# A change to a kernel

A Trainium2 kernel in raw Bass for eight cores. Each change is traced through the code before it is run; then its result is given, and at the end why.

## The inputs

From the reference program:

~~~python
D_MODEL = 1024
BATCH = 8
SEQ = 2048
DEPTH = 1
DEC_BATCH = 128
DEC_SEQ = 1
PAST_LEN = 16384
PAGE_SIZE = 128
N_META = 16
D_CONV = D_MODEL
CONV_A_W = 3
D_RNN = D_MODEL
N_RNN_HEADS = 16
RNN_HEAD_DIM = D_RNN // N_RNN_HEADS
CONV_B_W = 4
RG_C = 8.0
D_FF = 2816
D_IN = 3 * D_CONV + 2 * D_RNN + 2 * D_MODEL
EPS = 1e-6
kernel_name = "hybrid_shortconv_rglru_macaron_step"
def setup_inputs(seed: int = 0) -> dict:
    key = jax.random.key(seed)
    ks = iter(jax.random.split(key, 40))
    f32 = jnp.float32
    def nrm(shape, scale):
        return jax.random.normal(next(ks), shape, f32) * scale
    def gain(shape):
        return 1.0 + 0.05 * jax.random.normal(next(ks), shape, f32)
    L = DEPTH
    ac = jax.random.uniform(next(ks), (L, D_RNN), f32, 0.9, 0.999)
    a0 = ac ** (1.0 / RG_C)
    lam = jnp.log(a0) - jnp.log1p(-a0)
    return {
        'x_prompt': nrm((BATCH, SEQ, D_MODEL), 1.0),
        'x_sample': nrm((DEC_BATCH, DEC_SEQ, D_MODEL), 1.0),
        'state_conv_a': nrm((L, DEC_BATCH, CONV_A_W - 1, D_CONV), 1.0),
        'state_conv_b': nrm((L, DEC_BATCH, CONV_B_W - 1, D_RNN), 1.0),
        'state_rglru': nrm((L, DEC_BATCH, D_RNN), 0.5),
        'meta_tokens': nrm((N_META, D_MODEL), 1.0),
        'g_ffn1_pre': gain((L, D_MODEL)),
        'g_ffn1_post': gain((L, D_MODEL)),
        'w_ffn1_gate': nrm((L, D_MODEL, D_FF), D_MODEL ** -0.5),
        'w_ffn1_up': nrm((L, D_MODEL, D_FF), D_MODEL ** -0.5),
        'w_ffn1_down': nrm((L, D_FF, D_MODEL), D_FF ** -0.5),
        'g_mix_pre': gain((L, D_MODEL)),
        'g_mix_post': gain((L, D_MODEL)),
        'w_in': nrm((L, D_MODEL, D_IN), D_MODEL ** -0.5),
        'conv_a_w': nrm((L, CONV_A_W, D_CONV), CONV_A_W ** -0.5),
        'w_out_a': nrm((L, D_CONV, D_MODEL), D_CONV ** -0.5),
        'conv_b_w': nrm((L, CONV_B_W, D_RNN), CONV_B_W ** -0.5),
        'conv_b_b': nrm((L, D_RNN), 0.02),
        'w_rg_r': nrm((L, N_RNN_HEADS, RNN_HEAD_DIM, RNN_HEAD_DIM), RNN_HEAD_DIM ** -0.5),
        'b_rg_r': nrm((L, D_RNN), 0.02),
        'w_rg_i': nrm((L, N_RNN_HEADS, RNN_HEAD_DIM, RNN_HEAD_DIM), RNN_HEAD_DIM ** -0.5),
        'b_rg_i': nrm((L, D_RNN), 0.02),
        'rg_lambda': lam,
        'w_out_b': nrm((L, D_RNN, D_MODEL), D_RNN ** -0.5),
        'w_o': nrm((L, D_MODEL, D_MODEL), D_MODEL ** -0.5),
        'g_ffn2_pre': gain((L, D_MODEL)),
        'g_ffn2_post': gain((L, D_MODEL)),
        'w_ffn2_gate': nrm((L, D_MODEL, D_FF), D_MODEL ** -0.5),
        'w_ffn2_up': nrm((L, D_MODEL, D_FF), D_MODEL ** -0.5),
        'w_ffn2_down': nrm((L, D_FF, D_MODEL), D_FF ** -0.5),
    }
~~~

## The kernel

This version passes the check below. Parts that the changes do not touch are left out, as marked.

~~~python
from contextlib import ExitStack
import numpy as np
import concourse.bass as bass
import concourse.mybir as mybir
from concourse.bass_utils import run_bass_kernel_spmd
F32 = mybir.dt.float32
BF16 = mybir.dt.bfloat16
AF = mybir.ActivationFunctionType
ALU = mybir.AluOpType
NCORES = 8
D = 1024
KC = 8
DFF = 2816
HC = 22
NMETA = 16
SEQ = 2048
NSEQ = NMETA + SEQ
NSAMP = 16
NTOK = NSEQ + NSAMP
EPS = 1e-6
RG_C = 8.0
NPV = 17
NST_IN = 96
NST_OUT = 104
NS = 348
STREAMS = [(0, 348, 0), (348, 348, 0), (696, 346, 0), (1042, 346, 0), (1388, 346, 0), (1734, 330, 16)]
NTILE = 3
RING = 31744
RBLK = 256
LAG = 22528
LAG_START = 8192
NWSEM = 12
def _unit_list():
    u = []
    for i in range(11):
        u.append(("GU1", i, 4096))
    for i in range(8):
        u.append(("DN1", i, 2816))
    for i in range(8):
        u.append(("MA", i, 4096))
    for i in range(2):
        u.append(("MG", i, 4096))
    for i in range(8):
        u.append(("MO", i, 4096))
    for i in range(2):
        u.append(("WO", i, 4096))
    for i in range(11):
        u.append(("GU2", i, 4096))
    for i in range(8):
        u.append(("DN2", i, 2816))
    return u
UNIT_LIST = _unit_list()
UNIT_OFF = []
# ... lines 54 to 57 left out
WTOT = _o
NUNITS = len(UNIT_LIST)
def _fm(w, cols):
    kc = w.shape[0] // 128
# ... lines 62 to 65 left out
    for (kind, i, n), off in zip(UNIT_LIST, UNIT_OFF):
# ... lines 67 to 71 left out
        elif kind in ("DN1", "DN2"):
# ... lines 73 to 93 left out
SYNC_LAT = 0.12
ACT_TBL_COST = 1.3
WINDOW = 64
PE_EPS = 0.15
DMA_RATE = 175e3
class Bank:
    def __init__(self):
        self.at = None
        self.ops = []
class PS:
    def __init__(self, bank, n):
        self.bank = bank
        self.n = n
        self.shape = (128, n)
class Op:
    def __init__(self, idx, eng, fn, deps, dur, kind, semkey=None, tbl=None, issue=0.0, xfer=0.0, bank=None):
        self.idx = idx
        self.eng = eng
        self.fn = fn
        self.deps = deps
        self.dur = dur
        self.kind = kind
        self.semkey = semkey
        self.tbl = tbl
        self.issue = issue
        self.xfer = xfer
        self.bank = bank
        self.tag = None
        self.users = []
        self.done = False
        self.qprev = None
        self.qusers = []
        self.nwait = 0
        self.ready = 0.0
        self.start = 0.0
        self.end = 0.0
        self.pos = 0
        self.count = 0
class Sched:
    ENGS = ("pe", "act", "dve", "pool", "sp")
    def __init__(self):
        self.ops = []
        self.last_write = {}
        self.readers = {}
        self.last_dma_on_queue = {}
        self.tag = None
    def _deps(self, reads, writes):
        deps = set()
        for r in reads:
            w = self.last_write.get(r)
            if w is not None:
                deps.add(w)
        for w_ in writes:
            w = self.last_write.get(w_)
            if w is not None:
                deps.add(w)
            deps.update(self.readers.get(w_, ()))
        return deps
    def _commit(self, idx, reads, writes):
        for w in writes:
            self.last_write[w] = idx
# ... lines 155 to 157 left out
        for k in list(writes) + list(reads):
            if isinstance(k, Bank):
                k.ops.append(idx)
    def op(self, engname, fn, reads=(), writes=(), dur=0.5, tbl=None):
        deps = self._deps(reads, writes)
        bank = None
        if engname == "pe":
            for w in writes:
                if isinstance(w, Bank):
                    bank = w
        o = Op(len(self.ops), engname, fn, deps, dur, "c", tbl=tbl, bank=bank)
        o.tag = self.tag
        self.ops.append(o)
        self._commit(o.idx, reads, writes)
        return o.idx
    def dma(self, engname, semkey, fn, nbytes, reads=(), writes=(), extra_deps=()):
        deps = self._deps(reads, writes)
        deps.update(extra_deps)
        issue = 0.7 if engname == "pool" else 0.1
        o = Op(len(self.ops), engname, fn, deps, 2.0, "d", semkey=semkey, issue=issue, xfer=nbytes / DMA_RATE)
        o.qprev = self.last_dma_on_queue.get(engname)
        self.ops.append(o)
        self.last_dma_on_queue[engname] = o.idx
        self._commit(o.idx, reads, writes)
        return o.idx
# ... lines 183 to 186 left out
    def finalize(self):
        ops = self.ops
        for o in ops:
            o.nwait = len(o.deps)
            for d in o.deps:
                ops[d].users.append(o.idx)
# ... lines 193 to 196 left out
        heads = {e: 0 for e in self.ENGS}
        t_free = {e: 0.0 for e in self.ENGS}
        t_dma = 0.0
        cur_tbl = None
        banks = [None] * 8
        order = {e: [] for e in self.ENGS}
        remaining = len(ops)
        def bank_free():
            best = None
            for b in range(8):
                ref = banks[b]
                t = 0.0
                if ref is not None:
                    if not all(ops[i].done for i in ref.ops):
                        continue
                    t = max(ops[i].end for i in ref.ops) + SYNC_LAT
                if best is None or t < best[0]:
                    best = (t, b)
            return best
        def switches(tbl):
            if tbl is None or cur_tbl is None or tbl == cur_tbl:
                return False
            return not (tbl == "tanh" and cur_tbl in ("silu", "gelu"))
        while remaining:
            best = None
            fb = bank_free()
# ... lines 223 to 266 left out
            else:
                o.end = st + o.dur
                t_free[o.eng] = o.end
                if o.eng == "act" and o.tbl is not None:
                    if o.tbl != "tanh":
                        cur_tbl = o.tbl
                    elif cur_tbl not in ("silu", "gelu"):
                        cur_tbl = "silu"
            o.done = True
            order[o.eng].append(o)
            remaining -= 1
# ... lines 278 to 302 left out
        for e in self.ENGS:
            waited = {}
            lst = []
            for o in order[e]:
# ... lines 307 to 320 left out
                for k, v in need.items():
                    if waited.get(k, 0) < v:
                        waits.append((k, v))
                        waited[k] = v
# ... lines 325 to 333 left out
class Stm:
    def __init__(self, sig):
        self.sig = sig
        self.lane = sig % 2
        self.xb = sig % 3
        self.tok0, self.nq, self.nsamp = STREAMS[sig]
        self.n = self.nq + self.nsamp
        self.last = sig == len(STREAMS) - 1
def build_program():
    nc = bass.Bass("TRN2", target_bir_lowering=False)
    xin = nc.dram_tensor("xin", [128, KC * NTOK], F32, kind="ExternalInput").ap()
    stin = nc.dram_tensor("stin", [128, KC * NST_IN], F32, kind="ExternalInput").ap()
    par_d = nc.dram_tensor("par", [128, NPV * 8], F32, kind="ExternalInput").ap()
    wall = nc.dram_tensor("wall", [128, WTOT], F32, kind="ExternalInput").ap()
    wrg_d = nc.dram_tensor("wrg", [128, 2048], F32, kind="ExternalInput").ap()
    yout = nc.dram_tensor("yout", [128, KC * NTOK], F32, kind="ExternalOutput").ap()
    stout = nc.dram_tensor("stout", [128, KC * NST_OUT], F32, kind="ExternalOutput").ap()
    S = Sched()
    with ExitStack() as ctx:
        def sb(name, shape, dt):
            return ctx.enter_context(nc.sbuf_tensor(name, shape, dt))
        NSET = 2
        xs = sb("xs", [128, 3, KC, NS], F32)
        hy = sb("hy", [128, 2, KC * NS], F32)
        big = sb("big", [128, 2, HC * NS], BF16)
        wring = sb("wring", [128, RING], BF16)
        wrgs = sb("wrgs", [128, 2048], BF16)
        par = sb("par_sb", [128, NPV * 8], F32)
        dpar = sb("dpar", [128, 7 * 8], F32)
        ones = sb("ones", [128, 128], BF16)
        cst = sb("cstcol", [128, 2], F32)
        sqb = sb("sqb", [128, 2, 2, NS], BF16)
        sqp = sb("sqp", [128, 2, NS], BF16)
        rstd = sb("rstd", [128, 2, NS], F32)
        rpre = sb("rpre", [128, 2, NS], F32)
        sgb = sb("sgb", [128, 2, 4, NS], F32)
        stT = sb("stT", [128, KC, NST_IN], F32)
        SO = sb("SO", [128, KC, NST_OUT], F32)
        CAR = sb("CAR", [128, KC, 2, 3], F32)
        CARH = sb("CARH", [128, KC], F32)
        XB = sb("XB", [128, NSET, 2, NS + 4], F32)
        cbb = sb("cbb", [128, NSET, NS], F32)
        cbh = sb("cbh", [128, NSET, NS], BF16)
        B1 = sb("B1", [128, NSET, NS], F32)
        B2 = sb("B2", [128, NSET, NS], F32)
        B3 = sb("B3", [128, NSET, NS], F32)
        A2 = sb("A2", [128, NSET, NS], F32)
        P = ctx.enter_context(nc.psum_tensor("P", [128, 8, 512], F32))
        semnames = (["pe", "act", "dve", "pool", "sp", "cpar", "cst", "crg", "so"] +
                    [f"x0p{i}" for i in range(4)] + [f"x{i}" for i in range(3)] +
                    [f"y{i}" for i in range(3)] + [f"yl{i}" for i in range(4)] +
                    [f"w{i}" for i in range(NWSEM)])
        sems = {n: ctx.enter_context(nc.semaphore(n)) for n in semnames}
        HALF = KC * NS // 2
        y32 = [hy[:, s, :].rearrange("p (k t) -> p k t", k=KC) for s in range(2)]
        hbf = [hy[:, s, 0:HALF].bitcast(BF16).rearrange("p (k t) -> p k t", k=KC) for s in range(2)]
        mgbf = [hy[:, s, HALF:2 * HALF].bitcast(BF16).rearrange("p (k t) -> p k t", k=KC) for s in range(2)]
        hid = [big[:, s, :].rearrange("p (k t) -> p k t", k=HC) for s in range(2)]
        m32 = [big[:, s, 0:2 * KC * NS].bitcast(F32).rearrange("p (k t) -> p k t", k=KC) for s in range(2)]
        def R_h(kc, l): return ("hy", kc, l)
        def R_mg(kc, l): return ("hy", 8 + kc, l)
        def R_y32(oc, l): return [("hy", 2 * oc, l), ("hy", 2 * oc + 1, l)]
        def R_hid(hc, l): return ("big", hc, l)
        def R_ya(kc, l): return ("big", kc, l)
        def R_yb(kc, l): return ("big", 8 + kc, l)
        def R_m32(oc, l): return [("big", 2 * oc, l), ("big", 2 * oc + 1, l)]
        def R_xs(kc, sm): return ("xs", sm.xb, kc)
        def pcol(vi, kc):
            return par[:, vi * 8 + kc:vi * 8 + kc + 1]
        def dcol(vi, kc):
            return dpar[:, vi * 8 + kc:vi * 8 + kc + 1]
        def at(x):
            return P[:, x.bank.at, 0:x.n] if isinstance(x, PS) else x
        def rk(x):
            return [x.bank] if isinstance(x, PS) else []
        def fsz(ap):
            n = 1
            for d in ap.shape[1:]:
                n *= d
            return n
        def mm_group(bank, n, lhs_list, rhs_list, reads, start=True, stop=True):
            nk = len(lhs_list)
            def fn(e):
                out = P[:, bank.at, 0:n]
                ins = None
                for k in range(nk):
                    ins = e.matmul(out, lhs_list[k], rhs_list[k],
                                   start=(start and k == 0), stop=(stop and k == nk - 1))
                return ins
            S.op("pe", fn, reads=reads, writes=[bank], dur=nk * (n / 2400.0 + 0.003))
            return PS(bank, n)
        TBL = {AF.Silu: "silu", AF.Gelu_apprx_tanh: "gelu", AF.Exp: "lnexp", AF.Ln: "lnexp", AF.Tanh: "tanh"}
        def act(out, in_, func, reads, writes, bias=None, scale=None):
            kw = {}
            if bias is not None:
                kw["bias"] = bias
            if scale is not None:
                kw["scale"] = scale
            nptr = sum(1 for v in (bias, scale) if v is not None and not isinstance(v, (int, float)))
            return S.op("act", lambda e: e.activation(out=out, in_=at(in_), func=func, **kw),
                        reads=list(reads) + rk(in_), writes=writes, tbl=TBL.get(func),
                        dur=0.165 + (0.0 if isinstance(in_, PS) else 0.03) + 0.093 * nptr + fsz(out) * 0.00083)
        def vdur(out, nsrc):
            return (0.15 + fsz(out) / 960.0) if nsrc >= 2 else (0.19 + fsz(out) / 1800.0)
        def tt(out, in0, in1, op, reads, writes):
            return S.op("dve", lambda e: e.tensor_tensor(out=out, in0=at(in0), in1=at(in1), op=op),
                        reads=list(reads) + rk(in0) + rk(in1), writes=writes, dur=vdur(out, 2))
        def ts(out, in0, s1, s2, op0, op1, reads, writes):
            kw = {} if op1 is None else {"op1": op1}
            return S.op("dve", lambda e: e.tensor_scalar(out=out, in0=in0, scalar1=s1, scalar2=s2, op0=op0, **kw),
                        reads=reads, writes=writes, dur=vdur(out, 1) + (0.05 if op1 is not None else 0.0))
        def stt(out, in0, scalar, in1, op0, op1, reads, writes):
            return S.op("dve", lambda e: e.scalar_tensor_tensor(out=out, in0=at(in0), scalar=scalar, in1=at(in1),
                                                                op0=op0, op1=op1),
                        reads=list(reads) + rk(in0) + rk(in1), writes=writes, dur=vdur(out, 2) + 0.04)
        def scan(out, d0, d1, init, reads, writes):
            return S.op("dve", lambda e: e.tensor_tensor_scan(out=out, data0=d0, data1=d1, initial=init,
                                                              op0=ALU.mult, op1=ALU.add),
                        reads=reads, writes=writes, dur=0.2 + fsz(out) * 0.0021)
        def cp(out, in_, reads, writes):
            return S.op("dve", lambda e: e.tensor_copy(out=out, in_=in_), reads=reads, writes=writes,
                        dur=0.16 + fsz(out) / 1800.0)
        S.op("dve", lambda e: e.memset(ones[:, :], 1.0 / D), writes=["ones"], dur=0.1)
        S.op("dve", lambda e: e.memset(CAR[:, :, :, :], 0.0), writes=[("CAR", j) for j in range(KC)], dur=0.1)
        S.op("dve", lambda e: e.memset(CARH[:, :], 0.0), writes=[("CARH", j) for j in range(KC)], dur=0.1)
        S.op("dve", lambda e: e.memset(SO[:, :, 102:104], 0.0), writes=["SO_c"], dur=0.1)
        def blk(ap, tok0, n):
            return ap[:, KC * tok0:KC * (tok0 + n)].rearrange("p (k t) -> p k t", k=KC)
        def load_stream(sm, parts=1, extra=()):
# ... lines 463 to 473 left out
        def store_stream(sm, parts=1):
# ... lines 475 to 484 left out
        NU = NUNITS * NTILE
        def wkeys(u0, n):
            return [("w", b) for b in range(u0 // RBLK, (u0 + n + RBLK - 1) // RBLK)]
# ... lines 488 to 506 left out
        def ring_retire(g):
            ring["live"] = [x for x in ring["live"] if x[2] != g]
        SM = [Stm(i) for i in range(len(STREAMS))]
        def norm_stats(sm, pre):
            l, n = sm.lane, sm.n
            bank = Bank()
            ps = None
            for kc in range(KC):
                qb = kc % 2
                sq = sqp[:, qb, 0:n] if pre else sqb[:, l, qb, 0:n]
                key = ("sqp", qb) if pre else ("sqb", l, qb)
                act(sq, xs[:, sm.xb, kc, 0:n], AF.Square, [R_xs(kc, sm)], [key])
                ps = mm_group(bank, n, [ones[:, :]], [sq], reads=[key, "ones"],
                              start=(kc == 0), stop=(kc == KC - 1))
            rms_finish(ps, sm, rpre if pre else rstd, "rpre" if pre else "rstd")
        def rms_finish(ps, sm, buf, nm):
            l = sm.lane
            rv, key = buf[:, l, 0:sm.n], (nm, l)
            act(rv, ps, AF.Ln, [], [key], bias=EPS)
            act(rv, rv, AF.Exp, [key], [key], scale=-0.5)
        def norm_apply(sm, gvi, pre):
            l, n = sm.lane, sm.n
            rv, key = (rpre[:, l, 0:n], ("rpre", l)) if pre else (rstd[:, l, 0:n], ("rstd", l))
            for kc in range(KC):
                stt(hbf[l][:, kc, 0:n], xs[:, sm.xb, kc, 0:n], pcol(gvi, kc), rv,
                    ALU.mult, ALU.mult, [R_xs(kc, sm), key, "par"], [R_h(kc, l)])
        def evac_with_stats(ps, bS, sm, oc, dst32, dst_res, gain_col, pre_scale):
            l, n = sm.lane, sm.n
            qb = oc % 2
            sq = sqb[:, l, qb, 0:n]
            act(sq, ps, AF.Square, [], [("sqb", l, qb)], scale=pre_scale)
            act(dst32[l][:, oc, 0:n], ps, AF.Identity, DP_ALL, dst_res(oc, l), scale=gain_col)
            def stats():
                return mm_group(bS, n, [ones[:, :]], [sq], reads=[("sqb", l, qb), "ones"],
                                start=(oc == 0), stop=(oc == KC - 1))
            return stats
        def post_norm_residual(sm, ps, src32, src_res):
            l, n = sm.lane, sm.n
            rms_finish(ps, sm, rstd, "rstd")
            rb = rstd[:, l, 0:n].unsqueeze(1).broadcast_to([128, 2, n])
            for o2 in range(0, KC, 2):
                yv = src32[l][:, o2:o2 + 2, 0:n]
                yk = src_res(o2, l) + src_res(o2 + 1, l)
                xv = xs[:, sm.xb, o2:o2 + 2, 0:n]
                xk = [R_xs(o2, sm), R_xs(o2 + 1, sm)]
                tt(yv, yv, rb, ALU.mult, yk + [("rstd", l)], yk)
                tt(xv, xv, yv, ALU.add, xk + yk, xk)
        LS = [{"bS": None, "pend": None} for _ in range(2)]
        def wv(wp, off, kc_n, cols):
            return wring[:, wp + off:wp + off + kc_n * cols].rearrange("p (k c) -> p k c", k=kc_n)
        def u_gu(sm, u, wp, rk_w):
# ... lines 558 to 570 left out
        def u_dn(sm, oc, wp, rk_w, ghalf):
            l, n = sm.lane, sm.n
            L = LS[l]
# ... lines 574 to 585 left out
        def u_wo(sm, u, wp, rk_w):
            l, n = sm.lane, sm.n
            L = LS[l]
# ... lines 589 to 592 left out
            for bb in range(4):
                oc = 4 * u + bb
                pY = mm_group(Bank(), n, [wo[:, k, bb * 128:(bb + 1) * 128] for k in range(KC)],
                              [mgbf[l][:, k, 0:n] for k in range(KC)],
                              [R_mg(k, l) for k in range(KC)] + rk_w)
                if L["pend"] is not None:
                    L["pend"]()
                gcol = pcol(3, oc) if l == 0 else dcol(6, oc)
                L["pend"] = evac_with_stats(pY, L["bS"], sm, oc, m32, R_m32, gcol, 1.0 if l == 0 else 0.5)
            if u == 1:
                post_norm_residual(sm, L["pend"](), m32, R_m32)
        def u_ma(sm, j, wp, rk_w):
            l, n, nq = sm.lane, sm.n, sm.nq
            q = j % NSET
            w4 = wring[:, wp:wp + 4096].rearrange("p (s k c) -> p s k c", s=4, k=KC)
            rhs = [hbf[l][:, k, 0:n] for k in range(KC)]
            rd = [R_h(k, l) for k in range(KC)] + rk_w
            def grp(sidx):
                return mm_group(Bank(), n, [w4[:, sidx, k, :] for k in range(KC)], rhs, rd)
            p_bx = grp(3)
            p_ac = grp(1)
            p_ax = grp(2)
            p_ab = grp(0)
            kA, kB, kH = ("xa", q), ("xbv", q), ("xh", q)
            xa = XB[:, q, 0, :]
            xb = XB[:, q, 1, :]
            cp(XB[:, q, :, 1:4], CAR[:, j, :, :], [("CAR", j)], [kH])
            act(xb[:, 4:4 + n], p_bx, AF.Identity, [], [kB])
            act(xa[:, 4:4 + n], p_ac, AF.Identity, [], [kA])
            cbk = ("cb", q)
            cv = cbb[:, q, 0:nq]
            ts(cv, xb[:, 1:1 + nq], pcol(9, j), pcol(13, j), ALU.mult, ALU.add, [kB, kH, "par"], [cbk])
            tt(xa[:, 4:4 + n], p_ax, xa[:, 4:4 + n], ALU.mult, [kA], [kA])
            for k in (1, 2, 3):
                stt(cv, xb[:, 1 + k:1 + k + nq], pcol(9 + k, j), cv, ALU.mult, ALU.add, [kB, kH, cbk, "par"], [cbk])
            if sm.nsamp:
                cs = cbb[:, q, nq:n]
                ts(cs, stT[:, j, 32:48], pcol(9, j), pcol(13, j), ALU.mult, ALU.add, ["stT", cbk, "par"], [cbk])
                stt(cs, stT[:, j, 48:64], pcol(10, j), cs, ALU.mult, ALU.add, ["stT", cbk, "par"], [cbk])
                stt(cs, stT[:, j, 64:80], pcol(11, j), cs, ALU.mult, ALU.add, ["stT", cbk, "par"], [cbk])
                stt(cs, xb[:, 4 + nq:4 + n], pcol(12, j), cs, ALU.mult, ALU.add, [kB, cbk, "par"], [cbk])
            act(cbh[:, q, 0:n], cbb[:, q, 0:n], AF.Identity, [cbk], [("cbh", q)])
            p_zr = mm_group(Bank(), n, [wrgs[:, j * 128:(j + 1) * 128]], [cbh[:, q, 0:n]], [("cbh", q), "wrgs"])
            p_zi = mm_group(Bank(), n, [wrgs[:, 1024 + j * 128:1024 + (j + 1) * 128]], [cbh[:, q, 0:n]],
                            [("cbh", q), "wrgs"])
            K1, K2, K3 = ("B1", q), ("B2", q), ("B3", q)
            b1, b2, b3 = B1[:, q, 0:n], B2[:, q, 0:n], B3[:, q, 0:n]
            act(b1, p_zr, AF.Exp, DP_ALL, [K1], scale=-1.0, bias=dcol(0, j))
            act(b2, p_zi, AF.Exp, DP_ALL, [K2], scale=-1.0, bias=dcol(1, j))
            act(b1, b1, AF.Ln, [K1], [K1], bias=1.0)
            act(b1, b1, AF.Exp, [K1], [K1], scale=-1.0)
            act(b3, b1, AF.Exp, [K1] + DP_ALL, [K3], scale=dcol(2, j))
            act(b1, b1, AF.Exp, [K1] + DP_ALL, [K1], scale=dcol(5, j))
            act(b1, b1, AF.Ln, [K1], [K1], bias=1.0, scale=-1.0)
            act(b2, b2, AF.Ln, [K2], [K2], bias=1.0)
            stt(b1, b1, 0.5, b2, ALU.mult, ALU.subtract, [K1, K2], [K1])
            act(b1, b1, AF.Exp, [K1], [K1])
            a2k = ("A2", q)
            av = A2[:, q, 0:nq]
            ts(av, xa[:, 2:2 + nq], pcol(6, j), None, ALU.mult, None, [kA, kH, "par"], [a2k])
            stt(av, xa[:, 3:3 + nq], pcol(7, j), av, ALU.mult, ALU.add, [kA, kH, a2k, "par"], [a2k])
            stt(av, xa[:, 4:4 + nq], pcol(8, j), av, ALU.mult, ALU.add, [kA, a2k, "par"], [a2k])
            if sm.nsamp:
                as_ = A2[:, q, nq:n]
                ts(as_, stT[:, j, 0:16], pcol(6, j), None, ALU.mult, None, ["stT", a2k, "par"], [a2k])
                stt(as_, stT[:, j, 16:32], pcol(7, j), as_, ALU.mult, ALU.add, ["stT", a2k, "par"], [a2k])
                stt(as_, xa[:, 4 + nq:4 + n], pcol(8, j), as_, ALU.mult, ALU.add, [kA, a2k, "par"], [a2k])
            tt(hid[l][:, j, 0:n], p_ab, A2[:, q, 0:n], ALU.mult, [a2k], [R_ya(j, l)])
            if not sm.last:
                cp(CAR[:, j, :, :], XB[:, q, :, 1 + nq:4 + nq], [kA, kB, kH], [("CAR", j)])
            else:
                cp(SO[:, j, 16:32], xa[:, 4 + nq:4 + n], [kA], [("SO", j)])
                cp(SO[:, j, 64:80], xb[:, 4 + nq:4 + n], [kB], [("SO", j)])
                cp(SO[:, j, 96:98], xa[:, 2 + nq:4 + nq], [kA], [("SO", j)])
                cp(SO[:, j, 98:101], xb[:, 1 + nq:4 + nq], [kB], [("SO", j)])
            tt(b2, b1, cbb[:, q, 0:n], ALU.mult, [K1, cbk], [K2])
            scan(B1[:, q, 0:nq], B3[:, q, 0:nq], B2[:, q, 0:nq], CARH[:, j:j + 1], [K3, K2, K1, ("CARH", j)], [K1])
            if sm.nsamp:
                tt(B1[:, q, nq:n], B3[:, q, nq:n], stT[:, j, 80:96], ALU.mult, [K3, "stT", K1], [K1])
                tt(B1[:, q, nq:n], B1[:, q, nq:n], B2[:, q, nq:n], ALU.add, [K2, K1], [K1])
            act(hid[l][:, 8 + j, 0:n], b1, AF.Identity, [K1], [R_yb(j, l)])
            if not sm.last:
                cp(CARH[:, j:j + 1], B1[:, q, nq - 1:nq], [K1], [("CARH", j)])
            else:
                cp(SO[:, j, 80:96], B1[:, q, nq:n], [K1], [("SO", j)])
                cp(SO[:, j, 101:102], B1[:, q, nq - 1:nq], [K1], [("SO", j)])
                if j == KC - 1:
                    out_events.append(S.dma("sp", "so", lambda e: e.dma_start(
                        out=stout.rearrange("p (k t) -> p k t", k=KC), in_=SO[:, :, :]), 128 * KC * NST_OUT * 4,
                        reads=[("SO", jj) for jj in range(KC)] + ["SO_a", "SO_b", "SO_c"]))
        def u_mg(sm, u, wp, rk_w):
# ... lines 684 to 694 left out
        def u_mo(sm, oc, wp, rk_w):
# ... lines 696 to 700 left out
            p_gb = mm_group(Bank(), n, [w4[:, 3, k, :] for k in range(KC)], hr, hrd)
            g1, g2 = 2 * (oc % 2), 2 * (oc % 2) + 1
            k1, k2 = ("sgb", l, g1), ("sgb", l, g2)
            v1, v2 = sgb[:, l, g1, 0:n], sgb[:, l, g2, 0:n]
            for v, k, ps in ((v1, k1, p_ga), (v2, k2, p_gb)):
                if l == 0:
                    act(v, ps, AF.Exp, [], [k], scale=-1.0)
                    act(v, v, AF.Ln, [k], [k], bias=1.0)
                    act(v, v, AF.Exp, [k], [k], scale=-1.0)
                else:
                    act(v, ps, AF.Tanh, [], [k], scale=0.5)
            p_ya = mm_group(Bank(), n, [w4[:, 0, k, :] for k in range(KC)],
                            [hid[l][:, k, 0:n] for k in range(KC)], [R_ya(k, l) for k in range(KC)] + rk_w)
            p_yb = mm_group(Bank(), n, [w4[:, 1, k, :] for k in range(KC)],
                            [hid[l][:, 8 + k, 0:n] for k in range(KC)], [R_yb(k, l) for k in range(KC)] + rk_w)
            for v, k, ps in ((v1, k1, p_ya), (v2, k2, p_yb)):
                if l == 0:
                    tt(v, ps, v, ALU.mult, [k], [k])
                else:
                    stt(v, v, 1.0, ps, ALU.add, ALU.mult, [k], [k])
            tt(mgbf[l][:, oc, 0:n], v1, v2, ALU.add, [k1, k2], [R_mg(oc, l)])
        def run_unit(l, g):
            t, u = divmod(g, NUNITS)
            kind, i, nel = UNIT_LIST[u]
            S.tag = (l, t, kind, i)
            sm = SM[2 * t + l]
            wp = ring["slot"][g]
            kw = wkeys(wp, nel)
            if kind in ("GU1", "GU2"):
                u_gu(sm, i, wp, kw)
            elif kind == "DN1":
                u_dn(sm, i, wp, kw, 3)
                if i == KC - 1:
                    norm_stats(sm, False)
                    norm_apply(sm, 2, False)
            elif kind == "DN2":
                u_dn(sm, i, wp, kw, 4)
                if i == KC - 1:
                    store_stream(sm, 4 if sm.last else 1)
                    nxt = sm.sig + 2
                    if nxt < len(SM):
                        norm_apply(SM[nxt], 0, True)
                    if sm.sig + 3 < len(SM):
                        load_stream(SM[sm.sig + 3])
                        norm_stats(SM[sm.sig + 3], True)
            elif kind == "MA":
                u_ma(sm, i, wp, kw)
            elif kind == "MG":
                u_mg(sm, i, wp, kw)
            elif kind == "MO":
                u_mo(sm, i, wp, kw)
            elif kind == "WO":
                u_wo(sm, i, wp, kw)
                if i == 1:
                    norm_stats(sm, False)
                    norm_apply(sm, 4, False)
# ... lines 757 to 762 left out
        DP_ALL = ["par"] + [f"dpar{i}" for i in range(7)]
        norm_stats(SM[0], True)
        norm_apply(SM[0], 0, True)
        ts(dpar[:, 0:8], par[:, 14 * 8:15 * 8], -1.0, None, ALU.mult, None, ["par"], ["dpar0"])
        ts(dpar[:, 8:16], par[:, 15 * 8:16 * 8], -1.0, None, ALU.mult, None, ["par"], ["dpar1"])
        act(dpar[:, 16:24], par[:, 16 * 8:17 * 8], AF.Exp, ["par"], ["dpar2"], scale=-1.0)
        ts(dpar[:, 16:24], dpar[:, 16:24], 1.0, None, ALU.add, None, ["dpar2"], ["dpar2"])
        act(dpar[:, 16:24], dpar[:, 16:24], AF.Ln, ["dpar2"], ["dpar2"])
        ts(dpar[:, 16:24], dpar[:, 16:24], -RG_C, None, ALU.mult, None, ["dpar2"], ["dpar2"])
        ts(dpar[:, 24:32], par[:, 1 * 8:2 * 8], 0.5, None, ALU.mult, None, ["par"], ["dpar3"])
        ts(dpar[:, 32:40], par[:, 5 * 8:6 * 8], 0.5, None, ALU.mult, None, ["par"], ["dpar4"])
        ts(dpar[:, 40:48], dpar[:, 16:24], 2.0, None, ALU.mult, None, ["dpar2"], ["dpar5"])
        ts(dpar[:, 48:56], par[:, 3 * 8:4 * 8], 0.5, None, ALU.mult, None, ["par"], ["dpar6"])
        norm_stats(SM[1], True)
        norm_apply(SM[1], 0, True)
# ... lines 778 to 818 left out
            def _(e):
                replay("sp", e)
            @block.scalar
            def _(e):
                replay("act", e)
            @block.vector
            def _(e):
                replay("dve", e)
# ... lines 827 to 833 left out
_CACHE = {}
# ... lines 835 to 838 left out
def _blocks():
    return [(t0, nq + ns) for t0, nq, ns in STREAMS]
# ... lines 841 to 843 left out
def _to_fm(x):
    return np.ascontiguousarray(np.concatenate([_fm_block(x[r:r + n]) for r, n in _blocks()], axis=1))
def _unfm_block(a, n):
    return a.reshape(128, KC, n).transpose(2, 1, 0).reshape(n, D)
def _from_fm(y):
    return np.concatenate([_unfm_block(y[:, KC * r:KC * (r + n)], n) for r, n in _blocks()], axis=0)
def kernel(**inputs):
# ... lines 851 to 867 left out
    par = np.stack([np.asarray(v, np.float32).reshape(KC, 128).T for v in vecs], axis=1)
    par = np.ascontiguousarray(par.reshape(128, NPV * 8))
# ... lines 870 to 884 left out
    B = xp.shape[0]
# ... lines 886 to 911 left out
~~~

## The check

Each version is built for the chip and then run in the instruction-level simulator with its race detector on. The run must end, and the outputs must be finite and agree with the reference within bounds. A version can fail by a data race, a semaphore race, a deadlock, NaN or inf, wrong values, a read of memory that it has not written, or a refusal by the build. The simulator fills memory that was never written with NaN and refuses most reads of bytes that still belong to an earlier tile.

## Change 1, to the kernel above

~~~diff
--- before.py
+++ after.py
@@ -23,12 +23,15 @@
 NST_IN = 96
 NST_OUT = 104
 NS = 348
+NH = 352
+NB = 4
 STREAMS = [(0, 348, 0), (348, 348, 0), (696, 346, 0), (1042, 346, 0), (1388, 346, 0), (1734, 330, 16)]
 NTILE = 3
-RING = 31744
+RING = 32768
 RBLK = 256
 LAG = 22528
 LAG_START = 8192
+SQ_SCALE = -0.25 * (1.0 - 2.0 ** -23)
 NWSEM = 12
 def _unit_list():
     u = []
@@ -101,10 +104,13 @@
         self.at = None
         self.ops = []
 class PS:
-    def __init__(self, bank, n):
+    def __init__(self, bank, n, off=0):
         self.bank = bank
         self.n = n
+        self.off = off
         self.shape = (128, n)
+    def cut(self, a, b):
+        return PS(self.bank, b - a, self.off + a)
 class Op:
     def __init__(self, idx, eng, fn, deps, dur, kind, semkey=None, tbl=None, issue=0.0, xfer=0.0, bank=None):
         self.idx = idx
@@ -143,6 +149,8 @@
             w = self.last_write.get(r)
             if w is not None:
                 deps.add(w)
+            if isinstance(r, Bank):
+                deps.update(self.readers.get(r, ()))
         for w_ in writes:
             w = self.last_write.get(w_)
             if w is not None:
@@ -197,7 +205,7 @@
         heads = {e: 0 for e in self.ENGS}
         t_free = {e: 0.0 for e in self.ENGS}
         t_dma = 0.0
-        cur_tbl = None
+        cur_tbl = frozenset()
         banks = [None] * 8
         order = {e: [] for e in self.ENGS}
         remaining = len(ops)
@@ -214,9 +222,7 @@
                     best = (t, b)
             return best
         def switches(tbl):
-            if tbl is None or cur_tbl is None or tbl == cur_tbl:
-                return False
-            return not (tbl == "tanh" and cur_tbl in ("silu", "gelu"))
+            return tbl is not None and not (tbl & cur_tbl)
         while remaining:
             best = None
             fb = bank_free()
@@ -268,10 +274,7 @@
                 o.end = st + o.dur
                 t_free[o.eng] = o.end
                 if o.eng == "act" and o.tbl is not None:
-                    if o.tbl != "tanh":
-                        cur_tbl = o.tbl
-                    elif cur_tbl not in ("silu", "gelu"):
-                        cur_tbl = "silu"
+                    cur_tbl = (o.tbl & cur_tbl) or o.tbl
             o.done = True
             order[o.eng].append(o)
             remaining -= 1
@@ -354,7 +357,7 @@
             return ctx.enter_context(nc.sbuf_tensor(name, shape, dt))
         NSET = 2
         xs = sb("xs", [128, 3, KC, NS], F32)
-        hy = sb("hy", [128, 2, KC * NS], F32)
+        hy = sb("hy", [128, 2, KC * NH], F32)
         big = sb("big", [128, 2, HC * NS], BF16)
         wring = sb("wring", [128, RING], BF16)
         wrgs = sb("wrgs", [128, 2048], BF16)
@@ -369,14 +372,12 @@
         sgb = sb("sgb", [128, 2, 4, NS], F32)
         stT = sb("stT", [128, KC, NST_IN], F32)
         SO = sb("SO", [128, KC, NST_OUT], F32)
-        CAR = sb("CAR", [128, KC, 2, 3], F32)
+        HAL = sb("HAL", [128, 2, KC, 4], BF16)
         CARH = sb("CARH", [128, KC], F32)
-        XB = sb("XB", [128, NSET, 2, NS + 4], F32)
+        XA = sb("XA", [128, NSET, NS + 4], F32)
         cbb = sb("cbb", [128, NSET, NS], F32)
         cbh = sb("cbh", [128, NSET, NS], BF16)
-        B1 = sb("B1", [128, NSET, NS], F32)
-        B2 = sb("B2", [128, NSET, NS], F32)
-        B3 = sb("B3", [128, NSET, NS], F32)
+        B3x = sb("B3x", [128, 2, NS], F32)
         A2 = sb("A2", [128, NSET, NS], F32)
         P = ctx.enter_context(nc.psum_tensor("P", [128, 8, 512], F32))
         semnames = (["pe", "act", "dve", "pool", "sp", "cpar", "cst", "crg", "so"] +
@@ -384,9 +385,10 @@
                     [f"y{i}" for i in range(3)] + [f"yl{i}" for i in range(4)] +
                     [f"w{i}" for i in range(NWSEM)])
         sems = {n: ctx.enter_context(nc.semaphore(n)) for n in semnames}
-        HALF = KC * NS // 2
+        HALF = KC * NH // 2
         y32 = [hy[:, s, :].rearrange("p (k t) -> p k t", k=KC) for s in range(2)]
-        hbf = [hy[:, s, 0:HALF].bitcast(BF16).rearrange("p (k t) -> p k t", k=KC) for s in range(2)]
+        hpad = [hy[:, s, 0:HALF].bitcast(BF16).rearrange("p (k t) -> p k t", k=KC) for s in range(2)]
+        hbf = [hpad[s][:, :, 4:NH] for s in range(2)]
         mgbf = [hy[:, s, HALF:2 * HALF].bitcast(BF16).rearrange("p (k t) -> p k t", k=KC) for s in range(2)]
         hid = [big[:, s, :].rearrange("p (k t) -> p k t", k=HC) for s in range(2)]
         m32 = [big[:, s, 0:2 * KC * NS].bitcast(F32).rearrange("p (k t) -> p k t", k=KC) for s in range(2)]
@@ -398,12 +400,19 @@
         def R_yb(kc, l): return ("big", 8 + kc, l)
         def R_m32(oc, l): return [("big", 2 * oc, l), ("big", 2 * oc + 1, l)]
         def R_xs(kc, sm): return ("xs", sm.xb, kc)
+        B1 = [sgb[:, s, :, :] for s in range(2)]
+        B2 = [hy[:, s, HALF:2 * HALF].rearrange("p (r t) -> p r t", r=NB) for s in range(2)]
+        def B3(r, l):
+            return B3x[:, l, :] if r == 3 else big[:, l, (16 + 2 * r) * NS:(18 + 2 * r) * NS].bitcast(F32)
+        def R_b1(r, l): return [("sgb", l, r)]
+        def R_b2(r, l): return [R_mg(2 * r, l), R_mg(2 * r + 1, l)]
+        def R_b3(r, l): return [("B3x", l)] if r == 3 else [R_hid(16 + 2 * r, l), R_hid(17 + 2 * r, l)]
         def pcol(vi, kc):
             return par[:, vi * 8 + kc:vi * 8 + kc + 1]
         def dcol(vi, kc):
             return dpar[:, vi * 8 + kc:vi * 8 + kc + 1]
         def at(x):
-            return P[:, x.bank.at, 0:x.n] if isinstance(x, PS) else x
+            return P[:, x.bank.at, x.off:x.off + x.n] if isinstance(x, PS) else x
         def rk(x):
             return [x.bank] if isinstance(x, PS) else []
         def fsz(ap):
@@ -422,7 +431,9 @@
                 return ins
             S.op("pe", fn, reads=reads, writes=[bank], dur=nk * (n / 2400.0 + 0.003))
             return PS(bank, n)
-        TBL = {AF.Silu: "silu", AF.Gelu_apprx_tanh: "gelu", AF.Exp: "lnexp", AF.Ln: "lnexp", AF.Tanh: "tanh"}
+        TBL = {AF.Silu: frozenset(("silu",)), AF.Gelu_apprx_tanh: frozenset(("gelu",)),
+               AF.Exp: frozenset(("exp", "lnexp")), AF.Ln: frozenset(("lnexp",)),
+               AF.Tanh: frozenset(("exp", "silu", "gelu")), AF.Sqrt: frozenset(("sqrt",))}
         def act(out, in_, func, reads, writes, bias=None, scale=None):
             kw = {}
             if bias is not None:
@@ -451,11 +462,12 @@
                                                               op0=ALU.mult, op1=ALU.add),
                         reads=reads, writes=writes, dur=0.2 + fsz(out) * 0.0021)
         def cp(out, in_, reads, writes):
-            return S.op("dve", lambda e: e.tensor_copy(out=out, in_=in_), reads=reads, writes=writes,
-                        dur=0.16 + fsz(out) / 1800.0)
+            return S.op("dve", lambda e: e.tensor_copy(out=out, in_=at(in_)), reads=list(reads) + rk(in_),
+                        writes=writes, dur=0.16 + fsz(out) / 1800.0)
         S.op("dve", lambda e: e.memset(ones[:, :], 1.0 / D), writes=["ones"], dur=0.1)
-        S.op("dve", lambda e: e.memset(CAR[:, :, :, :], 0.0), writes=[("CAR", j) for j in range(KC)], dur=0.1)
+        S.op("dve", lambda e: e.memset(HAL[:, 1, :, :], 0.0), writes=[("HAL", 1)], dur=0.1)
         S.op("dve", lambda e: e.memset(CARH[:, :], 0.0), writes=[("CARH", j) for j in range(KC)], dur=0.1)
+        S.op("dve", lambda e: e.memset(cst[:, 0:1], 0.25), writes=["cstq"], dur=0.1)
         S.op("dve", lambda e: e.memset(SO[:, :, 102:104], 0.0), writes=["SO_c"], dur=0.1)
         def blk(ap, tok0, n):
             return ap[:, KC * tok0:KC * (tok0 + n)].rearrange("p (k t) -> p k t", k=KC)
@@ -527,9 +539,15 @@
         def norm_apply(sm, gvi, pre):
             l, n = sm.lane, sm.n
             rv, key = (rpre[:, l, 0:n], ("rpre", l)) if pre else (rstd[:, l, 0:n], ("rstd", l))
+            if gvi == 2:
+                cp(hpad[l][:, :, 0:4], HAL[:, (sm.sig + 1) % 2, :, :], [("HAL", (sm.sig + 1) % 2)],
+                   [R_h(kc, l) for kc in range(KC)])
             for kc in range(KC):
                 stt(hbf[l][:, kc, 0:n], xs[:, sm.xb, kc, 0:n], pcol(gvi, kc), rv,
                     ALU.mult, ALU.mult, [R_xs(kc, sm), key, "par"], [R_h(kc, l)])
+            if gvi == 2:
+                cp(HAL[:, sm.sig % 2, :, :], hpad[l][:, :, sm.nq:sm.nq + 4], [R_h(kc, l) for kc in range(KC)],
+                   [("HAL", sm.sig % 2)])
         def evac_with_stats(ps, bS, sm, oc, dst32, dst_res, gain_col, pre_scale):
             l, n = sm.lane, sm.n
             qb = oc % 2
@@ -597,85 +615,91 @@
                               [R_mg(k, l) for k in range(KC)] + rk_w)
                 if L["pend"] is not None:
                     L["pend"]()
-                gcol = pcol(3, oc) if l == 0 else dcol(6, oc)
-                L["pend"] = evac_with_stats(pY, L["bS"], sm, oc, m32, R_m32, gcol, 1.0 if l == 0 else 0.5)
+                L["pend"] = evac_with_stats(pY, L["bS"], sm, oc, m32, R_m32, dcol(6, oc), 0.5)
             if u == 1:
                 post_norm_residual(sm, L["pend"](), m32, R_m32)
         def u_ma(sm, j, wp, rk_w):
             l, n, nq = sm.lane, sm.n, sm.nq
             q = j % NSET
+            r = j % NB
             w4 = wring[:, wp:wp + 4096].rearrange("p (s k c) -> p s k c", s=4, k=KC)
-            rhs = [hbf[l][:, k, 0:n] for k in range(KC)]
             rd = [R_h(k, l) for k in range(KC)] + rk_w
-            def grp(sidx):
-                return mm_group(Bank(), n, [w4[:, sidx, k, :] for k in range(KC)], rhs, rd)
-            p_bx = grp(3)
-            p_ac = grp(1)
-            p_ax = grp(2)
-            p_ab = grp(0)
-            kA, kB, kH = ("xa", q), ("xbv", q), ("xh", q)
-            xa = XB[:, q, 0, :]
-            xb = XB[:, q, 1, :]
-            cp(XB[:, q, :, 1:4], CAR[:, j, :, :], [("CAR", j)], [kH])
-            act(xb[:, 4:4 + n], p_bx, AF.Identity, [], [kB])
-            act(xa[:, 4:4 + n], p_ac, AF.Identity, [], [kA])
+            def grp(sidx, halo):
+                return mm_group(Bank(), n + halo, [w4[:, sidx, k, :] for k in range(KC)],
+                                [hpad[l][:, k, 4 - halo:4 + n] for k in range(KC)], rd)
+            p_bx = grp(3, 4)
+            p_ac = grp(1, 2)
+            p_ax = grp(2, 2)
+            p_ab = grp(0, 0)
             cbk = ("cb", q)
             cv = cbb[:, q, 0:nq]
-            ts(cv, xb[:, 1:1 + nq], pcol(9, j), pcol(13, j), ALU.mult, ALU.add, [kB, kH, "par"], [cbk])
-            tt(xa[:, 4:4 + n], p_ax, xa[:, 4:4 + n], ALU.mult, [kA], [kA])
-            for k in (1, 2, 3):
-                stt(cv, xb[:, 1 + k:1 + k + nq], pcol(9 + k, j), cv, ALU.mult, ALU.add, [kB, kH, cbk, "par"], [cbk])
+            act(cbb[:, q, 0:n], p_bx.cut(4, 4 + n), AF.Identity, ["par"], [cbk], scale=pcol(12, j), bias=pcol(13, j))
+            kA = ("xa", q)
+            xa = XA[:, q, :]
+            act(xa[:, 0:n + 2], p_ac, AF.Identity, [], [kA])
+            for k in (2, 1, 0):
+                stt(cv, p_bx.cut(1 + k, 1 + k + nq), pcol(9 + k, j), cv, ALU.mult, ALU.add, [cbk, "par"], [cbk])
             if sm.nsamp:
                 cs = cbb[:, q, nq:n]
-                ts(cs, stT[:, j, 32:48], pcol(9, j), pcol(13, j), ALU.mult, ALU.add, ["stT", cbk, "par"], [cbk])
-                stt(cs, stT[:, j, 48:64], pcol(10, j), cs, ALU.mult, ALU.add, ["stT", cbk, "par"], [cbk])
-                stt(cs, stT[:, j, 64:80], pcol(11, j), cs, ALU.mult, ALU.add, ["stT", cbk, "par"], [cbk])
-                stt(cs, xb[:, 4 + nq:4 + n], pcol(12, j), cs, ALU.mult, ALU.add, [kB, cbk, "par"], [cbk])
+                for k in range(3):
+                    stt(cs, stT[:, j, 32 + 16 * k:48 + 16 * k], pcol(9 + k, j), cs, ALU.mult, ALU.add,
+                        ["stT", cbk, "par"], [cbk])
+                cp(SO[:, j, 64:80], p_bx.cut(4 + nq, 4 + n), [], [("SO", j)])
+                cp(SO[:, j, 98:101], p_bx.cut(1 + nq, 4 + nq), [], [("SO", j)])
             act(cbh[:, q, 0:n], cbb[:, q, 0:n], AF.Identity, [cbk], [("cbh", q)])
+            tt(xa[:, 0:n + 2], p_ax, xa[:, 0:n + 2], ALU.mult, [kA], [kA])
             p_zr = mm_group(Bank(), n, [wrgs[:, j * 128:(j + 1) * 128]], [cbh[:, q, 0:n]], [("cbh", q), "wrgs"])
             p_zi = mm_group(Bank(), n, [wrgs[:, 1024 + j * 128:1024 + (j + 1) * 128]], [cbh[:, q, 0:n]],
                             [("cbh", q), "wrgs"])
-            K1, K2, K3 = ("B1", q), ("B2", q), ("B3", q)
-            b1, b2, b3 = B1[:, q, 0:n], B2[:, q, 0:n], B3[:, q, 0:n]
-            act(b1, p_zr, AF.Exp, DP_ALL, [K1], scale=-1.0, bias=dcol(0, j))
-            act(b2, p_zi, AF.Exp, DP_ALL, [K2], scale=-1.0, bias=dcol(1, j))
-            act(b1, b1, AF.Ln, [K1], [K1], bias=1.0)
-            act(b1, b1, AF.Exp, [K1], [K1], scale=-1.0)
-            act(b3, b1, AF.Exp, [K1] + DP_ALL, [K3], scale=dcol(2, j))
-            act(b1, b1, AF.Exp, [K1] + DP_ALL, [K1], scale=dcol(5, j))
-            act(b1, b1, AF.Ln, [K1], [K1], bias=1.0, scale=-1.0)
-            act(b2, b2, AF.Ln, [K2], [K2], bias=1.0)
-            stt(b1, b1, 0.5, b2, ALU.mult, ALU.subtract, [K1, K2], [K1])
-            act(b1, b1, AF.Exp, [K1], [K1])
+            K1, K2, K3 = R_b1(r, l), R_b2(r, l), R_b3(r, l)
+            b1, b2, b3 = B1[l][:, r, 0:n], B2[l][:, r, 0:n], B3(r, l)[:, 0:n]
+            act(b1, p_zr, AF.Tanh, DP_ALL, K1, scale=0.5, bias=dcol(0, j))
+            act(b2, p_zi, AF.Tanh, DP_ALL, K2, scale=0.5, bias=dcol(1, j))
+            act(b3, b1, AF.Exp, K1 + DP_ALL, K3, scale=dcol(5, j), bias=dcol(5, j))
+            act(b1, b1, AF.Exp, K1 + DP_ALL, K1, scale=dcol(2, j), bias=dcol(2, j))
+            stt(b2, b2, 1.0, cbb[:, q, 0:n], ALU.add, ALU.mult, K2 + [cbk], K2)
             a2k = ("A2", q)
             av = A2[:, q, 0:nq]
-            ts(av, xa[:, 2:2 + nq], pcol(6, j), None, ALU.mult, None, [kA, kH, "par"], [a2k])
-            stt(av, xa[:, 3:3 + nq], pcol(7, j), av, ALU.mult, ALU.add, [kA, kH, a2k, "par"], [a2k])
-            stt(av, xa[:, 4:4 + nq], pcol(8, j), av, ALU.mult, ALU.add, [kA, a2k, "par"], [a2k])
+            ts(av, xa[:, 0:nq], pcol(6, j), None, ALU.mult, None, [kA, "par"], [a2k])
+            stt(av, xa[:, 1:1 + nq], pcol(7, j), av, ALU.mult, ALU.add, [kA, a2k, "par"], [a2k])
+            stt(av, xa[:, 2:2 + nq], pcol(8, j), av, ALU.mult, ALU.add, [kA, a2k, "par"], [a2k])
             if sm.nsamp:
                 as_ = A2[:, q, nq:n]
                 ts(as_, stT[:, j, 0:16], pcol(6, j), None, ALU.mult, None, ["stT", a2k, "par"], [a2k])
                 stt(as_, stT[:, j, 16:32], pcol(7, j), as_, ALU.mult, ALU.add, ["stT", a2k, "par"], [a2k])
-                stt(as_, xa[:, 4 + nq:4 + n], pcol(8, j), as_, ALU.mult, ALU.add, [kA, a2k, "par"], [a2k])
+                stt(as_, xa[:, 2 + nq:2 + n], pcol(8, j), as_, ALU.mult, ALU.add, [kA, a2k, "par"], [a2k])
             tt(hid[l][:, j, 0:n], p_ab, A2[:, q, 0:n], ALU.mult, [a2k], [R_ya(j, l)])
+            if sm.last:
+                cp(SO[:, j, 16:32], xa[:, 2 + nq:2 + n], [kA], [("SO", j)])
+                cp(SO[:, j, 96:98], xa[:, nq:2 + nq], [kA], [("SO", j)])
+            if j % NB != NB - 1:
+                return
+            j0 = j - NB + 1
+            b1, b2 = B1[l], B2[l]
+            k1 = [k for x in range(NB) for k in R_b1(x, l)]
+            act(b1[:, :, 0:n], b1[:, :, 0:n], AF.Sqrt, k1 + ["cstq"], k1, scale=SQ_SCALE, bias=cst[:, 0:1])
+            for x in range(0, NB, 2):
+                kp1 = R_b1(x, l) + R_b1(x + 1, l)
+                kp2 = R_b2(x, l) + R_b2(x + 1, l)
+                tt(b2[:, x:x + 2, 0:n], b1[:, x:x + 2, 0:n], b2[:, x:x + 2, 0:n], ALU.mult, kp1 + kp2, kp2)
+                for y in (x, x + 1):
+                    jj = j0 + y
+                    b3 = B3(y, l)
+                    scan(b1[:, y, 0:nq], b3[:, 0:nq], b2[:, y, 0:nq], CARH[:, jj:jj + 1],
+                         R_b3(y, l) + R_b2(y, l) + R_b1(y, l) + [("CARH", jj)], R_b1(y, l))
+                    if sm.nsamp:
+                        tt(b1[:, y, nq:n], b3[:, nq:n], stT[:, jj, 80:96], ALU.mult,
+                           R_b3(y, l) + R_b1(y, l) + ["stT"], R_b1(y, l))
+                        tt(b1[:, y, nq:n], b1[:, y, nq:n], b2[:, y, nq:n], ALU.add, R_b2(y, l) + R_b1(y, l), R_b1(y, l))
+                act(hid[l][:, 8 + j0 + x:10 + j0 + x, 0:n], b1[:, x:x + 2, 0:n], AF.Identity, kp1,
+                    [R_yb(j0 + x, l), R_yb(j0 + x + 1, l)])
+            hk = [("CARH", jj) for jj in range(j0, j0 + NB)]
             if not sm.last:
-                cp(CAR[:, j, :, :], XB[:, q, :, 1 + nq:4 + nq], [kA, kB, kH], [("CAR", j)])
+                cp(CARH[:, j0:j0 + NB], b1[:, :, nq - 1], k1, hk)
             else:
-                cp(SO[:, j, 16:32], xa[:, 4 + nq:4 + n], [kA], [("SO", j)])
-                cp(SO[:, j, 64:80], xb[:, 4 + nq:4 + n], [kB], [("SO", j)])
-                cp(SO[:, j, 96:98], xa[:, 2 + nq:4 + nq], [kA], [("SO", j)])
-                cp(SO[:, j, 98:101], xb[:, 1 + nq:4 + nq], [kB], [("SO", j)])
-            tt(b2, b1, cbb[:, q, 0:n], ALU.mult, [K1, cbk], [K2])
-            scan(B1[:, q, 0:nq], B3[:, q, 0:nq], B2[:, q, 0:nq], CARH[:, j:j + 1], [K3, K2, K1, ("CARH", j)], [K1])
-            if sm.nsamp:
-                tt(B1[:, q, nq:n], B3[:, q, nq:n], stT[:, j, 80:96], ALU.mult, [K3, "stT", K1], [K1])
-                tt(B1[:, q, nq:n], B1[:, q, nq:n], B2[:, q, nq:n], ALU.add, [K2, K1], [K1])
-            act(hid[l][:, 8 + j, 0:n], b1, AF.Identity, [K1], [R_yb(j, l)])
-            if not sm.last:
-                cp(CARH[:, j:j + 1], B1[:, q, nq - 1:nq], [K1], [("CARH", j)])
-            else:
-                cp(SO[:, j, 80:96], B1[:, q, nq:n], [K1], [("SO", j)])
-                cp(SO[:, j, 101:102], B1[:, q, nq - 1:nq], [K1], [("SO", j)])
+                sk = [("SO", jj) for jj in range(j0, j0 + NB)]
+                cp(SO[:, j0:j0 + NB, 80:96], b1[:, :, nq:n], k1, sk)
+                cp(SO[:, j0:j0 + NB, 101:102], b1[:, :, nq - 1:nq], k1, sk)
                 if j == KC - 1:
                     out_events.append(S.dma("sp", "so", lambda e: e.dma_start(
                         out=stout.rearrange("p (k t) -> p k t", k=KC), in_=SO[:, :, :]), 128 * KC * NST_OUT * 4,
@@ -702,22 +726,14 @@
             g1, g2 = 2 * (oc % 2), 2 * (oc % 2) + 1
             k1, k2 = ("sgb", l, g1), ("sgb", l, g2)
             v1, v2 = sgb[:, l, g1, 0:n], sgb[:, l, g2, 0:n]
-            for v, k, ps in ((v1, k1, p_ga), (v2, k2, p_gb)):
-                if l == 0:
-                    act(v, ps, AF.Exp, [], [k], scale=-1.0)
-                    act(v, v, AF.Ln, [k], [k], bias=1.0)
-                    act(v, v, AF.Exp, [k], [k], scale=-1.0)
-                else:
-                    act(v, ps, AF.Tanh, [], [k], scale=0.5)
+            act(v1, p_ga, AF.Tanh, [], [k1], scale=0.5)
+            act(v2, p_gb, AF.Tanh, [], [k2], scale=0.5)
             p_ya = mm_group(Bank(), n, [w4[:, 0, k, :] for k in range(KC)],
                             [hid[l][:, k, 0:n] for k in range(KC)], [R_ya(k, l) for k in range(KC)] + rk_w)
             p_yb = mm_group(Bank(), n, [w4[:, 1, k, :] for k in range(KC)],
                             [hid[l][:, 8 + k, 0:n] for k in range(KC)], [R_yb(k, l) for k in range(KC)] + rk_w)
-            for v, k, ps in ((v1, k1, p_ya), (v2, k2, p_yb)):
-                if l == 0:
-                    tt(v, ps, v, ALU.mult, [k], [k])
-                else:
-                    stt(v, v, 1.0, ps, ALU.add, ALU.mult, [k], [k])
+            stt(v1, v1, 1.0, p_ya, ALU.add, ALU.mult, [k1], [k1])
+            stt(v2, v2, 1.0, p_yb, ALU.add, ALU.mult, [k2], [k2])
             tt(mgbf[l][:, oc, 0:n], v1, v2, ALU.add, [k1, k2], [R_mg(oc, l)])
         def run_unit(l, g):
             t, u = divmod(g, NUNITS)
@@ -763,15 +779,15 @@
         DP_ALL = ["par"] + [f"dpar{i}" for i in range(7)]
         norm_stats(SM[0], True)
         norm_apply(SM[0], 0, True)
-        ts(dpar[:, 0:8], par[:, 14 * 8:15 * 8], -1.0, None, ALU.mult, None, ["par"], ["dpar0"])
-        ts(dpar[:, 8:16], par[:, 15 * 8:16 * 8], -1.0, None, ALU.mult, None, ["par"], ["dpar1"])
+        ts(dpar[:, 0:8], par[:, 14 * 8:15 * 8], 0.5, None, ALU.mult, None, ["par"], ["dpar0"])
+        ts(dpar[:, 8:16], par[:, 15 * 8:16 * 8], 0.5, None, ALU.mult, None, ["par"], ["dpar1"])
         act(dpar[:, 16:24], par[:, 16 * 8:17 * 8], AF.Exp, ["par"], ["dpar2"], scale=-1.0)
         ts(dpar[:, 16:24], dpar[:, 16:24], 1.0, None, ALU.add, None, ["dpar2"], ["dpar2"])
         act(dpar[:, 16:24], dpar[:, 16:24], AF.Ln, ["dpar2"], ["dpar2"])
         ts(dpar[:, 16:24], dpar[:, 16:24], -RG_C, None, ALU.mult, None, ["dpar2"], ["dpar2"])
         ts(dpar[:, 24:32], par[:, 1 * 8:2 * 8], 0.5, None, ALU.mult, None, ["par"], ["dpar3"])
         ts(dpar[:, 32:40], par[:, 5 * 8:6 * 8], 0.5, None, ALU.mult, None, ["par"], ["dpar4"])
-        ts(dpar[:, 40:48], dpar[:, 16:24], 2.0, None, ALU.mult, None, ["dpar2"], ["dpar5"])
+        ts(dpar[:, 40:48], dpar[:, 16:24], 0.5, None, ALU.mult, None, ["dpar2"], ["dpar5"])
         ts(dpar[:, 48:56], par[:, 3 * 8:4 * 8], 0.5, None, ALU.mult, None, ["par"], ["dpar6"])
         norm_stats(SM[1], True)
         norm_apply(SM[1], 0, True)
~~~

### Trace

1. Hunks in order.
- Constants: `NH = 352`, `NB = 4`, `RING` 31744 to 32768, `SQ_SCALE`.
- `PS` gains `off` and `cut`.
- `_deps`: readers of a `Bank` are chained.
- `cur_tbl`, `switches`, `TBL`: table model as sets.
- Buffers: `hy` grows; `CAR`, `XB`, `B1..B3` go; `HAL`, `XA`, `B3x` come.
- Views `hpad`, `hbf`; `B1` on `sgb`, `B2` on the `mgbf` half of `hy`, `B3` on `big`.
- `at` uses the offset; `cp` accepts PSUM; memsets of `HAL[:, 1]` and `cst[:, 0:1]`.
- `norm_apply`: halo copies for `gvi == 2`.
- `u_wo`, `u_mo`: lane 1's tanh form for both lanes.
- `u_ma`: halo matmuls, tanh gates, Sqrt and scans batched over four j.
- `dpar` 0, 1, 5 rescaled.
The deciding lines of `_commit`, `finalize`, `ring_fill`, `u_gu`, `u_dn`, `u_mg` and the main loop are left out and are not guessed at.

2. Space, bytes per partition. Added: `hy` 256, `wring` 2048, `HAL` 128, `XA` 2816, `B3x` 2784, total 8032. Removed: `CAR` 192, `XB` 5632, `B1..B3` 8352, total 14176. SBUF shrinks by 6144. PSUM: `n + halo` is at most 352 fp32, inside a 512-column bank.

3. Do the keys still cover the bytes of `hy`? `HALF = 1408` fp32. An `hpad` row is 352 bf16 = 704 B, so key ("hy", kc) is 704 B. An `mgbf` row is 704 B, key 8+oc. A `y32` row is 352 fp32 = 1408 B, keys 2oc and 2oc+1. A `B2` row is 1408/4 = 352 fp32, row r at `R_mg(2r)`, `R_mg(2r+1)`. All four agree. `hbf` starts 8 B into a row and is 348 wide, equal to `NS`.
`B3(r)` for r = 0, 1, 2 spans `big` rows 16-17, 18-19, 20-21, keyed by `R_hid`; byte offset 16·348·2 = 11136 is a multiple of 4, and 696 bf16 give 348 fp32. `R_ya`, `R_yb` and `R_m32` use rows 0-15. r = 3 goes to `B3x`. Whether `u_mg` uses rows 16-21 is left out; it runs after the MA units, under keys of the same family.

4. Halo contents. `hpad` column 4+t holds token t. The save `hpad[l][:, :, sm.nq:sm.nq + 4]` takes tokens nq-4..nq-1, all written by the `stt` loop above it under `R_h`. Stream 0 reads `HAL[1]` (memset 0) and writes `HAL[0]`; stream 1 reads `HAL[0]` and writes `HAL[1]`; stream 2 reads `HAL[1]`; stream 5 reads `HAL[0]`, written by stream 4. For stream 5, columns 330..333 are tokens 326..329, before the samples. A zero halo gives zero projections, since no bias is applied, matching the old zeroed `CAR`.
Is the program order right? Stream s must be traced before stream s+1 at DN1 i = 7. The old `CAR` and the kept `CARH` chain stream s to s+1 at the MA units, which needs the same lane order. `HAL` sits one unit earlier with the same offset between lanes. The read carries key ("HAL", (sig+1)%2), so `_deps` adds the writer, and the later overwrite picks up `self.readers`.
Columns 0:4 hold `y32` bytes before the copy; `cp(hpad[l][:, :, 0:4], ...)` declares all `R_h` as writes, so it follows the readers of `y32`. The `gvi` 0 and 4 cases read only `hbf`.

5. Convolution B. `p_bx` column c is token c-4. `cut(4, 4+n)` is token t with `pcol(12)` and bias `pcol(13)`. `cut(1+k, ...)` is token t-3+k with `pcol(9+k)`: k = 2 gives t-1, k = 0 gives t-3, as in the old `xb[:, 1 + k:...]`. Samples get w3·x+b from the `act` over `0:n`, then `stT` 32, 48, 64 with weights 9, 10, 11. `SO[64:80]` is `cut(4+nq, 4+n)`, `SO[98:101]` tokens nq-3..nq-1. `nsamp` is non-zero only for the last stream.
Legality: each `stt` and `cp` has one PSUM input; the Trainium skill, page "PSUM — Partial Sum Buffer", allows one per VectorE instruction. The same page warns that ScalarE and VectorE reading one bank at once collide. The new `if isinstance(r, Bank): deps.update(self.readers.get(r, ()))` orders each reader after the earlier ones; besides, the `stt` ops depend on the `act` through `cbk`, and the `cp` ops are traced after it. `rk(in_)` registers the copies in `bank.ops`, so `bank_free` holds the bank until they are done.

6. Convolution A. `p_ac`, `p_ax` have n+2 columns, column c is token c-2. `xa[0:n+2]` fits in 352. Taps `xa[0:]`, `[1:]`, `[2:]` are t-2, t-1, t with weights 6, 7, 8. `SO[96:98] = xa[nq:nq+2]` is tokens nq-2, nq-1, and samples start at 2+nq. `p_ab` with halo 0 reads `hpad[4:4+n]`.

7. Gate arithmetic. With c = `dpar2` = -8·softplus(-λ), r = (1+tanh(0.5z+0.5b))/2. `b3 = exp(0.5c·th + 0.5c) = exp(c·r) = a`; `b1 = exp(c·th + c) = a²`. `b3` reads `b1` before the in-place write, which waits on it as a reader of `K1`. `b2 = (th_i+1)·cb = 2i·cb`. The Sqrt gives sqrt(0.25 - 0.25·a²(1-2⁻²³)) ≈ 0.5·sqrt(1-a²), and the product is i·cb·sqrt(1-a²), the old value. Can the argument go negative? That needs a² above 1+1.2e-7. c is negative and th ≥ -1, so the exponent is at most 0; only an Exp result above 1 at an exponent near 0 would do it. With c between -0.105 and -0.001, that needs r below about 1e-3, z near -7, and then an inexact Exp as well. Not expected.

8. Batching, by hand. j = 0..3 fill rows r = 0..3 (q = 0, 1, 0, 1); `cbb[q]` is consumed by the `stt` into `b2` within its own unit, so q can be reused. j = 3: j0 = 0, Sqrt over four rows, x = 0 scans jj = 0, 1 and writes `hid` rows 8:10, x = 2 scans jj = 2, 3 and writes rows 10:12. j = 7: j0 = 4, rows 12:14 and 14:16. j = 4 rewrites row 0 after its readers through `K1`, `K2`, `K3`. The row buffers `B1`, `B2` and `B3` are per lane, so the other lane's interleaved units do not touch them. `CARH[:, j0:j0+4]` takes `b1[:, :, nq - 1]`, a [128, 4] strided read along the partition, matching shape; `B1` is `sgb` with four rows. The early `return` skips only the batch; the `stout` DMA at j = 7 is reached and reads all ("SO", jj).

9. `cst[:, 0:1]`. The memset writes it under "cstq" and the Sqrt reads "cstq". No printed line uses `cst` otherwise; any use in the omitted lines is unknown. The bias is a [128, 1] fp32 SBUF pointer, legal for ACTIVATE.

10. `u_mo`, `u_wo`. (th+1)·y = 2σ·y, so `mgbf` is doubled; `dcol(6)` = 0.5·gain and `pre_scale` 0.5 undo it on both lanes. `mgbf` overwrites `B2` bytes under `R_mg` after the scans, and `v1`, `v2` use the `sgb` keys of `R_b1`.

11. Scheduler. `switches` now returns true for the first table; this alters modelled time only. The Trainium skill, page "ScalarE: Activation LUTs", says a compiler pass places the loads. Dependencies still point to earlier indices. Each PSUM bank is drained inside its own unit, but a unit may now also wait on another stream's `HAL`; that edge parallels the old `CAR` edge. `RING` = 128·`RBLK` is larger than before.

12. Weighing. No fault was found in the printed lines. The riskiest new access is the shared reading of `p_bx` by ScalarE and VectorE, closed by the `Bank` reader line in `_deps` and the `cbk` key; next is the `HAL` hand-over, closed by its keys. Residual risks are the omitted uses of `cst` and of the reshaped `hy` views, and a builder check on the new operands. The forecast is a pass.

Verdict before the run: it passes the check (chance of passing: 77 in 100).

### Result

The version passed the check.

## Why change 1 passed

A near version failed with a data race:

~~~text
PsumBankConflict: PSUM bank conflict (core 0): DVE READ(P) and the earlier Activation READ(P) both use PSUM bank 5, partitions 0-31, and nothing orders them: the earlier instruction is Activation instruction #1026 and engine DVE is only synchronized with Activation instructions through #1024.
Prior Instruction I-2488 : ACT Activation out=[dt.float32@SO_set+98:[[832, 128], [1, 3]]] in=[dt.float32@P_set+2891:[[4096, 128], [1, 3]], 0, 1, 0] func=ActivationFunctionType.Identity  update:S[act]++1
[cut]
~~~

From that version to this one:

~~~diff
--- before.py
+++ after.py
@@ -150,4 +150,6 @@
             if w is not None:
                 deps.add(w)
+            if isinstance(r, Bank):
+                deps.update(self.readers.get(r, ()))
         for w_ in writes:
             w = self.last_write.get(w_)
@@ -461,6 +463,6 @@
                         reads=reads, writes=writes, dur=0.2 + fsz(out) * 0.0021)
         def cp(out, in_, reads, writes):
-            return S.op("dve", lambda e: e.tensor_copy(out=out, in_=in_), reads=reads, writes=writes,
-                        dur=0.16 + fsz(out) / 1800.0)
+            return S.op("dve", lambda e: e.tensor_copy(out=out, in_=at(in_)), reads=list(reads) + rk(in_),
+                        writes=writes, dur=0.16 + fsz(out) / 1800.0)
         S.op("dve", lambda e: e.memset(ones[:, :], 1.0 / D), writes=["ones"], dur=0.1)
         S.op("dve", lambda e: e.memset(HAL[:, 1, :, :], 0.0), writes=[("HAL", 1)], dur=0.1)
@@ -643,6 +645,6 @@
                     stt(cs, stT[:, j, 32 + 16 * k:48 + 16 * k], pcol(9 + k, j), cs, ALU.mult, ALU.add,
                         ["stT", cbk, "par"], [cbk])
-                act(SO[:, j, 64:80], p_bx.cut(4 + nq, 4 + n), AF.Identity, [], [("SO", j)])
-                act(SO[:, j, 98:101], p_bx.cut(1 + nq, 4 + nq), AF.Identity, [], [("SO", j)])
+                cp(SO[:, j, 64:80], p_bx.cut(4 + nq, 4 + n), [], [("SO", j)])
+                cp(SO[:, j, 98:101], p_bx.cut(1 + nq, 4 + nq), [], [("SO", j)])
             act(cbh[:, q, 0:n], cbb[:, q, 0:n], AF.Identity, [cbk], [("cbh", q)])
             tt(xa[:, 0:n + 2], p_ax, xa[:, 0:n + 2], ALU.mult, [kA], [kA])
~~~

The exposed place is `p_bx` in `u_ma`, whose bank is now read by both ScalarE and VectorE. The Trainium skill, page "PSUM — Partial Sum Buffer", states that two engines on one bank and quadrant collide, reads against reads included; the message applies the same rule.

In the near version, I-2488 writes `SO_set+98` from `P_set+2891`. 2891 = 5·512 + 331 and 331 = `1 + nq` for `nq` = 330, so it is `act(SO[:, j, 98:101], p_bx.cut(1 + nq, 4 + nq), ...)` at j = 0 of the last stream. It named no `cbk`, and `_deps` gave a reader only the bank's last writer. The VectorE reader, likely one of the `stt(cv, p_bx.cut(1 + k, 1 + k + nq), ...)`, waited through `cbk` on the first `act` alone.

The passing version moves both copies to VectorE through `cp`, which registers the bank with `rk(in_)`, and adds `if isinstance(r, Bank): deps.update(self.readers.get(r, ()))`. That line matters for the copies: they carry no `cbk`, so it is their declared order after the ScalarE read into `cbb`. Either fix alone: not run.

The trace in hindsight. Step 5 decided it, naming the shared read of `p_bx` and the `Bank` reader line. Its aside that the copies "are traced after it" adds no order; the chain supplies it.

Step 11 is false in "Each PSUM bank is drained inside its own unit": `L["bS"]` accumulates from oc = 0 in unit u = 0 to oc = 7 in u = 1. Its "this alters modelled time only" is too narrow as well: `bank_free` picks a PSUM bank by the modelled `end` times, so a changed time can change the bank that an op gets.

Steps 3, 4, 5, 9 and 11 rested on left-out lines (`u_mg`, main loop, `_commit`, `cst`, `finalize`). The pass settles `cst`, the `hy` views and the build. Step 7's Sqrt argument on other inputs: not run.

To carry over. When a change lets ScalarE and VectorE read the same PSUM result directly, list every reader of that bank and check that each cross-engine pair has a dependency, because a tracker that links readers only to the writer leaves read against read unordered.
